# A change to a kernel

A Trainium2 kernel in raw Bass. Each change is traced through the code before it is run; then its result is given, and at the end why.

## The inputs

From the reference program:

~~~python
D_MODEL = 1024
BATCH = 1
SEQ = 256
DEPTH = 1
D_MIX = D_MODEL
RWKV_WIDTH = D_MIX // 2
RWKV_HEAD_DIM = 64
RWKV_HEADS = RWKV_WIDTH // RWKV_HEAD_DIM
DECAY_LORA = 64
ICLR_LORA = 64
GATE_LORA = 128
GLA_V_WIDTH = D_MIX - RWKV_WIDTH
GLA_HEADS = 4
GLA_DV = GLA_V_WIDTH // GLA_HEADS
GLA_DK = GLA_DV // 2
GLA_K_WIDTH = GLA_HEADS * GLA_DK
GLA_GATE_LORA = 16
GLA_TAU = 16.0
GLA_CHUNK = 16
N_GROUPS = 4
EXPERTS_PER_GROUP = 8
N_EXPERTS = N_GROUPS * EXPERTS_PER_GROUP
TOP_K = 2
D_EXPERT = 512
MOE_BLOCK = 128
RMS_EPS = 1e-6
RWKV_GN_EPS = 64e-5
RWKV_SPLITS = (RWKV_WIDTH, RWKV_WIDTH, RWKV_WIDTH, DECAY_LORA, DECAY_LORA, ICLR_LORA, ICLR_LORA, GATE_LORA)
GLA_SPLITS = (GLA_K_WIDTH, GLA_K_WIDTH, GLA_V_WIDTH, GLA_GATE_LORA, GLA_GATE_LORA, GLA_V_WIDTH)
RWKV_COLS = sum(RWKV_SPLITS)
D_IN_PROJ = RWKV_COLS + sum(GLA_SPLITS)
DEPTH_2 = 2
GRID_W = 64
CTX_LEN = 256
HEAD_DIM = 64
A_HEADS = 8
A_KV_HEADS = 2
A_GROUP = A_HEADS // A_KV_HEADS
B_HEADS = 4
C_GROUPS = 4
def setup_inputs(seed=0):
    out = dict(first_inputs(seed))
    for name, value in second_inputs(seed + 1).items():
        if name != "x":
            out[name + "_2"] = value
    return out
def setup_inputs(seed=0):
    import zlib
    import numpy as np
    out = dict(_drawn_inputs(seed))
    spreads = {}
    factors = {'rw_w2_f': 2.878,
     'rw_w2_b': 5.372,
     'rw_a0_b': 3.223,
     'rw_k_k': 2.775,
     'rw_ln_b': 8.0,
     'moe_b_coarse': 5.755,
     'moe_b_fine': 4.007,
     'norm_g_2': 2.901,
     'qk_g_2': 8.0,
     'diff_lam_2': 5.869,
     'diff_subln_g_2': 6.459}
    for name, (base, spread) in spreads.items():
        noise = np.random.default_rng([zlib.crc32(name.encode()), seed]).standard_normal(out[name].shape)
        drawn = base * np.exp(spread * noise) if base else spread * noise
        out[name] = jnp.asarray(drawn.astype(out[name].dtype))
    for name, factor in factors.items():
        out[name] = (out[name] * factor).astype(out[name].dtype)
    return out
~~~

## The kernel

This version passes the check below. Parts that the changes do not touch are left out, as marked.

~~~python
from contextlib import ExitStack
import math
import numpy as np
import concourse.bass as bass
from concourse import mybir
F32 = mybir.dt.float32
F32R = mybir.dt.float32r
BF16 = mybir.dt.bfloat16
U16 = mybir.dt.uint16
ACT = mybir.ActivationFunctionType
ALU = mybir.AluOpType
AX_X = mybir.AxisListType.X
P = 128
D = 1024
KT = D // P
TX = 256
T2 = 2 * TX
RW = 512
NCH = RW // P
HD = 64
NG = 4
EPG = 8
NE = NG * EPG
DE = 512
DFF = 2816
NMOD = 9
RMS_EPS = 1e-6
GN_EPS = 64e-5
KAPPA = math.exp(-0.5)
TAU = 16.0
SLAB = 2048
NSLOT = 9
FB = 256
FT = FB // P
S_WIN = 0
N_WIN = 14
S_ADA = S_WIN + N_WIN
N_ADA = 2 * NMOD * D // FB
S_WOUT = S_ADA + N_ADA
S_MOE = S_WOUT + 4
B_MOE = NE * DE // FB
S_LAYER = S_MOE + 3 * B_MOE
B_FFN = DFF // FB
L_FFN0 = 0
L_WIN = 3 * B_FFN
L_MERGE = L_WIN + 11
L_WOUT = L_MERGE + 18
L_FFN1 = L_WOUT + 4
N_LAYER = L_FFN1 + 3 * B_FFN
NSLABS = S_LAYER + 2 * N_LAYER
SMALL = [("ln1", 8), ("mu", 15), ("w0", 8), ("a0", 8), ("kk", 4), ("ka", 4), ("rk", 4), ("lnw", 4),
         ("lnb", 4), ("gb", 4), ("gn", 4), ("ln2", 8), ("lnf", 8), ("rb", 36), ("ng", 48), ("qkg", 8),
         ("sub", 2), ("lam", 8), ("bada", 144), ("c", 16), ("eps", 3)]
MIXP = [("router", 288), ("w2", 512), ("a2", 512), ("g2", 512), ("gw2", 256)]
ATTC = [("cs", 1024), ("c128", 128), ("s128", 128), ("cos", 256), ("sin", 256)]
KEEPC = [("ident", 128), ("o1024", 128), ("o128", 128), ("bo64", 128), ("rot", 128)]
MASKC = [("mask4", 1024), ("level", 1792), ("reset", 1024)]
ADA_KK, ADA_PREP, ADA_MAT, ADA_GLA, ADA_GMAT = 4, 12, 1, 8, 2
def places(layout):
    at, out = 0, {}
    for name, n in layout:
        out[name] = (at, n)
        at += n
    return out, at
def build(nc, slabs, xT, ctxT, small, mixp, attc, keepc, maskc, out):
    SM, NSM = places(SMALL)
    MP, NMP = places(MIXP)
    CA, NCA = places(ATTC)
    CK, NCK = places(KEEPC)
    CM, NCM = places(MASKC)
    ctx = ExitStack()
    with ctx:
        def sb(name, n):
            return ctx.enter_context(nc.sbuf_tensor(name, [P, n], F32))
# ... lines 75 to 88 left out
        def over(name, base, first, n):
            return nc.alloc_sbuf_tensor_at(name, [P, n], F32R, offset=base + 4 * first)
# ... lines 91 to 94 left out
        W_WHI = KT * T2 + 3 * 2 * FT * T2
        whi = over("whi", wk_at, W_WHI, 3 * SLAB)
        W_FS = W_WHI + 3 * SLAB
        bank = [ctx.enter_context(nc.psum_tensor(f"bank{i}", [P, 512], F32)) for i in range(8)]
        def v3(t, off, a, b):
            return t[:, off:off + a * b].rearrange("p (a b) -> p a b", b=b)
        def v4(t, off, a, b, c):
            return t[:, off:off + a * b * c].rearrange("p (a b c) -> p a b c", b=b, c=c)
        def v5(t, off, a, b, c, d):
            return t[:, off:off + a * b * c * d].rearrange("p (a b c d) -> p a b c d", b=b, c=c, d=d)
        XT = v3(xt_, 0, KT, T2)
        HT = v3(ht_, 0, KT, T2)
        AC = v3(ac_, 0, KT, T2)
        MOD = v4(mods, 0, 2, 72, 2)
        IDENT = keep[:, CK["ident"][0]:CK["ident"][0] + P]
        O1024 = keep[:, CK["o1024"][0]:CK["o1024"][0] + P]
        O128 = keep[:, CK["o128"][0]:CK["o128"][0] + P]
        BO64 = keep[:, CK["bo64"][0]:CK["bo64"][0] + P]
        ROT = keep[:, CK["rot"][0]:CK["rot"][0] + P]
        def pc(name, i=0, n=1):
            o = SM[name][0] + i
            return par[:, o:o + n]
        def b3(b, a=None):
            return bank[b][:, :].rearrange("p (a b) -> p a b", a=a)
        def mp(name):
            return wk[:, MP[name][0]:MP[name][0] + MP[name][1]]
        W_P = NMP
        PT_ = v3(wk, W_P, 20, TX)
        W_KK = W_P + 20 * TX
        KK = v3(wk, W_KK, 4, TX)
        W_KR = W_KK + 1024
        KR = v5(wk, W_KR, 4, 2, 2, P)
        W_BT = W_KR + 2048
        BT = v3(wk, W_BT, 4, TX)
        W_KH = W_BT + 1024
        KH = v3(wk, W_KH, 4, TX)
        W_VT = W_KH + 1024
        VT = v3(wk, W_VT, 2, RW)
        W_Y = W_VT + 1024
        YT = v3(wk, W_Y, 4, TX)
        W_KDS = W_Y + 1024
        KDS = v3(wk, W_KDS, 4, TX)
        W_TAIL = W_KDS + 1024
        W1 = wk[:, W_TAIL:W_TAIL + 512]
        SA = wk[:, W_TAIL + 512:W_TAIL + 1024]
        ST = v3(wk, W_TAIL + 1024, 4, HD)
        BTK = wk[:, W_TAIL + 1280:W_TAIL + 1792]
        KHK = wk[:, W_TAIL + 1792:W_TAIL + 2304]
        MT = v3(ac_, 0, 8, 512)
        TI = [v3(ht_, 512 * g, 4, P) for g in range(2)]
        TTI = [v3(ht_, 1024 + 512 * g, 4, P) for g in range(2)]
        X1 = [v3(ht_, 2048 + 512 * g, 4, P) for g in range(2)]
        AO = [v3(ht_, 3072 + 512 * g, 4, P) for g in range(2)]
        SG_, C_, CI_, CX_ = (v3(ac_, 1024 * i, 4, TX) for i in range(4))
        E2_ = v3(ht_, 0, 4, TX)
        CR = tiny[:, 0:4]
        OMKA = tiny[:, 4:8]
        NCST = NCM // 2
        cbf = cst[:, 0:NCST].bitcast(BF16)
        MASK4 = cbf[:, CM["mask4"][0]:CM["mask4"][0] + 1024].rearrange("p (d n) -> p d n", d=2)
        LEVEL = cbf[:, CM["level"][0]:CM["level"][0] + 1792].rearrange("p (d l n) -> p d l n", d=2, l=7)
        RESET = cbf[:, CM["reset"][0]:CM["reset"][0] + 1024]
        def p_tile(i):
            return PT_[:, i, :] if i < 20 else XT[:, i - 20, TX:T2]
        GV = XT[:, 0:4, TX:T2]
        GOG = XT[:, 4:8, TX:T2]
        U_, AB_, GC_, GCI_ = (v3(ac_, 1024 * i, 4, TX) for i in range(4))
        GE1, GE3 = (v3(ht_, 1024 * i, 4, TX) for i in range(2))
        QH = v3(wk, W_KR, 4, TX)
        KG = v3(wk, W_KR + 1024, 4, TX)
        DT = v5(wk, W_BT, 2, 2, 4, P)
        OT = v3(wk, W_VT, 4, TX)
        VG = v3(wk, W_TAIL, 2, 512)
        KGT = v4(wk, W_TAIL + 1024, 2, 2, P)
        STG = v4(wk, W_TAIL + 1536, 2, 2, P)
        CRG = tiny[:, 8:12]
        CEN, SQM, RSM, TB = (v3(ac_, 1024 * i, 4, TX) for i in range(4))
        MIX = v3(ht_, 0, 8, TX)
        SIL = v3(ht_, 2048, 4, TX)
        RSG = v3(ht_, 3072, 4, TX)
        W_R = 8192
        LG = v3(wk, W_R, 2, 36)
        RT = [v3(wk, W_R + 128 + 64 * i, 2, NE) for i in range(8)]
        RC = [v3(wk, W_R + 700 + 8 * i, 2, NG) for i in range(4)]
        R1 = [wk[:, W_R + 760 + 2 * i:W_R + 762 + 2 * i] for i in range(8)]
        COMB = v3(rs, 0, 2, NE)
        HHI = v3(hhi, 0, KT, T2)
        HLO = v3(hlo, 0, KT, T2)
        FHI = [v3(fhl, 2 * FT * T2 * i, FT, T2) for i in range(3)]
        FLO = [v3(fhl, 2 * FT * T2 * i + FT * T2, FT, T2) for i in range(3)]
        FS = [wk[:, W_FS + T2 * i:W_FS + T2 * (i + 1)] for i in range(2)]
        CBS = [wk[:, W_FS + 2 * T2 + TX * i:W_FS + 2 * T2 + TX * (i + 1)] for i in range(3)]
        DG = v3(wk, W_FS + 2 * T2 + 3 * TX, 2, P)
        QK = v3(wk, 0, 13, T2)
        VA = v3(wk, 6656, 4, P)
        VB = v3(wk, 7168, 4, 512)
        UC = v3(wk, 9216, 4, 512)
        YC = v3(wk, 11264, 4, T2)
        SQ = [wk[:, 13312 + 512 * i:13824 + 512 * i] for i in range(2)]
        RQ = [wk[:, 14336 + 512 * i:14848 + 512 * i] for i in range(2)]
        RTMP = [wk[:, 15360 + TX * i:15360 + TX * (i + 1)] for i in range(2)]
        FTM = [wk[:, 16128 + 512 * i:16640 + 512 * i] for i in range(2)]
        PR = [[ac_[:, 1024 * q + 512 * m:1024 * q + 512 * m + 512] for m in range(2)] for q in range(2)]
        PTR = [[v3(ac_, 2048 + 1024 * q + 512 * m, 4, P) for m in range(2)] for q in range(2)]
        GS = [QK[:, 9 + i, :] for i in range(2)]
        GTMP = [QK[:, 11 + i, :] for i in range(2)]
        ca = {n: cst[:, o:o + k] for n, (o, k) in CA.items()}
        CS = ca["cs"].rearrange("p (a b) -> p a b", a=2)
        AMOD = v3(tiny, 16, 8, 2)
        GMOD = v3(tiny, 32, 8, 2)
        NM = tiny[:, 48:52]
        RSUM = tiny[:, 52:56]
        RREC = tiny[:, 56:60]
        LAMV = tiny[:, 60:64]
        LAME = tiny[:, 64:66]
        NLAM = tiny[:, 66:67]
        SUBS = tiny[:, 68:69]
        CSIL = v3(tiny, 72, 8, 2)
        SROW = [wk[:, W_TAIL - 0 + 2304 - 0 + 256 * i:W_TAIL + 2304 + 256 * (i + 1)] for i in range(2)]
        sems = {}
        def sem(name):
            return sems[name]
        for name in (
# ... lines 218 to 223 left out
            sems[name] = ctx.enter_context(nc.semaphore("s_" + name))
        for g in range(2):
            for name in ("ao", "x1", "x1c", "tb", "tu"):
                sems[f"{name}{g}"] = ctx.enter_context(nc.semaphore(f"s_{name}{g}"))
        ld = [ctx.enter_context(nc.semaphore(f"s_slab{i}")) for i in range(NSLOT)]
        def slab(n):
            return ring[:, (n % NSLOT) * SLAB:(n % NSLOT + 1) * SLAB]
        def whi_of(rel):
            return whi[:, (rel % 3) * SLAB:(rel % 3 + 1) * SLAB]
        def wlo_of(n):
            return wlo[:, (n % NSLOT) * SLAB:(n % NSLOT + 1) * SLAB]
        def slab_wait(eng, n, i=None, turns=0):
            value = 16 * (n // NSLOT + 1)
            eng.wait_ge(ld[n % NSLOT], value if i is None else i * (16 * turns) + value)
        def at(base, i, step):
            return base if i is None else i * step + base
        def wait_at(eng, s, base, i=None, step=0):
            if i is None:
                if base > 0:
                    eng.wait_ge(s, base)
            else:
                assert base > 0
                eng.wait_ge(s, i * step + base)
        PH = []
        pairs = drains = splits = 0
        for which in range(5):
            T = [TX, T2, T2, T2, TX][which]
# ... lines 251 to 259 left out
            splits += 3 * nb
        def gate_slab(b):
            return max(3 * b - 1, 0)
        def down_slab(ph, b):
            return 3 * b + 4 if b < ph["nb"] - 1 else 3 * b + 2
        def ffn_walk(ph, loop, step):
            pre, un, turns = ph["pre"], ph["unroll"], ph["turns"]
            for b in range(pre):
                step(b, None)
            with loop(0, turns) as i:
                for b in range(pre, pre + un):
                    step(b, i)
            for b in range(pre + un * turns, ph["nb"]):
                step(b, None)
        def jobs(l):
            nq = T2 // P if l == 0 else TX // P
            return [(k, j, q) for k in "ab" for j in range(4) for q in range(nq)]
        def qk_tiles(l):
            tq = T2 if l == 0 else TX
            return ([(j, j // 2, j % 2, tq, 0) for j in range(4)] + [(4, 2, 0, T2, 1)]
                    + [(5 + j, 3 + j // 2, j % 2, tq, 2) for j in range(4)]
                    + [(9 + j, 5 + j // 2, j % 2, T2, 3) for j in range(4)])
# ... lines 282 to 323 left out
        def _(pe):
            owed = [0]
            def used(n):
                owed[0] += n
            def group(o, pairs, signal=None):
                last = None
                for k, (a, b) in enumerate(pairs):
                    last = pe.matmul(o, a, b, start=k == 0, stop=k == len(pairs) - 1)
                    if k == 0 and owed[0] and len(pairs) > 1:
                        last.then_inc(sem("slab_used"), owed[0])
                        owed[0] = 0
                if signal is not None:
                    last.then_inc(sem(signal), 1)
            def norm(n, T):
                for j in range(KT):
                    pe.wait_ge(sem("sq"), KT * n + j + 1)
                    mm = pe.matmul(bank[7][:, 0:T], O1024, AC[:, j, 0:T], start=j == 0, stop=j == KT - 1)
                mm.then_inc(sem("ss"), 1)
            def w8(n, half):
                s = slab(n).rearrange("p (k c) -> p k c", k=KT)
                return [s[:, k, half * P:(half + 1) * P] for k in range(KT)]
            ada_n = [0]
            def ada_t(n):
                pe.wait_ge(sem("adr"), n + 1)
                for h in range(2):
                    t = pe.transpose(bank[6 + n % 2][:, 256 + 2 * h:258 + 2 * h],
                                     SROW[n % 2][0:2, h * P:(h + 1) * P], IDENT[0:2, 0:2])
                t.then_inc(sem("adt"), 1)
# ... lines 352 to 526 left out
            for j in range(4):
                mm = pe.matmul(b3(j // 2, 2)[:, j % 2, :], BO64, YT[:, j, :], start=True, stop=True)
            mm.then_inc(sem("ym"), 1)
            pe.wait_ge(sem("ysq"), 1)
            for j in range(4):
                mm = pe.matmul(b3(2 + j // 2, 2)[:, j % 2, :], BO64, SQM[:, j, :], start=True, stop=True)
            mm.then_inc(sem("yv"), 1)
            pe.wait_ge(sem("ybon"), 1)
            for j in range(4):
                mm = pe.matmul(b3(j // 2, 2)[:, j % 2, :], BO64, TB[:, j, :], start=True, stop=True)
            mm.then_inc(sem("ybc2"), 1)
            for j in range(4):
                mm = pe.matmul(b3(4 + j // 2, 2)[:, j % 2, :], mp("g2")[:, j * P:(j + 1) * P], p_tile(14),
                               start=True, stop=True)
            mm.then_inc(sem("yg"), 1)
            pe.wait_ge(sem("gsq"), 1)
            for j in range(4):
                mm = pe.matmul(b3(2 + j // 2, 2)[:, j % 2, :], O128, SQM[:, j, :], start=True, stop=True)
            mm.then_inc(sem("gss"), 1)
            ada(N_ADA - ada_n[0])
            pe.wait_ge(sem("mixr"), 1)
            for n in range(4):
                slab_wait(pe, S_WOUT + n)
                for half in range(2):
                    group(b3(n, 2)[:, half, :], [(w, MIX[:, k, :]) for k, w in enumerate(w8(S_WOUT + n, half))],
                          "wo" if half else None)
                used(1)
# ... lines 554 to 556 left out
            for tt in range(2):
                group(bank[tt][:, 0:36], [(HT[:, k, tt * P:(tt + 1) * P], router[:, k, :]) for k in range(KT)],
                      "lg" if tt else None)
            pe.wait_ge(sem("rout2"), 1)
            def ffn(ph):
                T, s0, q0, m0, w0, nd = ph["T"], ph["s0"], ph["q0"], ph["m0"], ph["w0"], ph["nd"]
                un = ph["unroll"]
                nbk = 2 if ph["moe"] else 4
                def expert(e, i):
                    wait_at(pe, sem("dg"), e + 1, i, un // 2)
                    if i is not None or e:
                        wait_at(pe, sem("cb"), e, i, un // 2)
                    for tt in range(2):
                        mm = pe.matmul(bank[6][:, tt * P:(tt + 1) * P], O1024, DG[:, tt, :], start=True, stop=True)
                    mm.then_inc(sem("cbm"), 1)
                def halves(rel, k, c0, parts):
                    c = slice(c0, c0 + P)
                    return (whi_of(rel).rearrange("p (k c) -> p k c", k=parts)[:, k, c],
                            wlo_of(s0 + rel).rearrange("p (k c) -> p k c", k=parts)[:, k, c])
                def first_layer(b, i, rel, bank0, read, signal):
                    wait_at(pe, sem("wlo"), w0 + rel + 1, i, 3 * un)
                    for ft in range(FT):
                        wait_at(pe, sem(read), q0 + 2 * b + ft - 1, i, 2 * un)
                        pairs3 = []
                        for k in range(KT):
                            hi, lo = halves(rel, k, ft * P, KT)
                            pairs3 += [(hi, HHI[:, k, 0:T]), (hi, HLO[:, k, 0:T]), (lo, HHI[:, k, 0:T])]
                        group(bank[bank0 + ft][:, 0:T], pairs3, signal)
                    used(1)
                def down(b, i):
                    rel = down_slab(ph, b)
                    wait_at(pe, sem("wlo"), w0 + rel + 1, i, 3 * un)
                    wait_at(pe, sem("av"), q0 + 2 * b + 2, i, 2 * un)
                    per = KT // nd
                    for m in range(nd):
                        if b * nd + m >= nbk or i is not None:
                            wait_at(pe, sem("ad"), m0 + b * nd + m - nbk + 1, i, un * nd)
                        for j in range(m * per, (m + 1) * per):
                            pairs3 = []
                            for k in range(FT):
                                hi, lo = halves(rel, k, j * P, FT)
                                fh, fl = FHI[b % 3][:, k, 0:T], FLO[b % 3][:, k, 0:T]
                                pairs3 += [(hi, fh), (hi, fl), (lo, fh)]
                            group(bank[4 + m % nbk][:, (j % per) * T:(j % per + 1) * T], pairs3,
                                  "dd" if j % per == per - 1 else None)
                    used(1)
                def step(b, i):
                    if ph["moe"] and b % 2 == 0:
                        expert(b // 2, i)
                    first_layer(b, i, gate_slab(b), 0, "sl", "gg")
                    first_layer(b, i, gate_slab(b) + 1, 2, "fm", "uu")
                    if b or i is not None:
                        down(b - 1, i)
                pe.wait_ge(sem("hl"), ph["h0"] + KT)
                ffn_walk(ph, pe.Fori, step)
                down(ph["nb"] - 1, None)
            ffn(PH[0])
            norm(2, TX)
            for l in range(2):
# ... lines 616 to 621 left out
                pe.wait_ge(sem("lam"), l + 1)
                pe.matmul(bank[7][:, 0:2], BO64, LAMV[:, 0:2], start=True, stop=True).then_inc(sem("lamd"), 1)
                tiles = qk_tiles(l)
                q0 = 13 * l
                def project(i):
                    t, s, half, T, _ = tiles[i]
                    if half == 0:
                        slab_wait(pe, sl0 + L_WIN + s)
                    if i >= 2:
                        pe.wait_ge(sem("qn"), q0 + i - 1)
                    group(bank[i % 2][:, 0:T], [(w, HT[:, k, 0:T]) for k, w in enumerate(w8(sl0 + L_WIN + s, half))],
                          "qp")
                    if half:
# ... lines 635 to 642 left out
                def square(i):
                    T = tiles[i][3]
                    pe.wait_ge(sem("qs"), q0 + i + 1)
                    pe.matmul(bank[2 + i % 2][:, 0:T], BO64, SQ[i % 2][:, 0:T], start=True, stop=True
                              ).then_inc(sem("qss"), 1)
                def rotate(i):
                    pe.wait_ge(sem("qn"), q0 + i + 1)
                    if i >= 2:
                        pe.wait_ge(sem("qd"), q0 + i - 1)
                    pe.matmul(bank[4 + i % 2][:, 0:TX], ROT, QK[:, tiles[i][0], 0:TX], start=True, stop=True
                              ).then_inc(sem("qr"), 1)
# ... lines 654 to 681 left out
                def four2(n):
                    pe.wait_ge(sem("f1c"), f0 + n + 1)
                    if n >= 2:
                        pe.wait_ge(sem("f2c"), f0 + n - 1)
                    group(bank[2 + n % 2][:, 0:TX], [(ca["c128"], FTM[n % 2][:, 0:TX]),
                                                     (ca["s128"], FTM[n % 2][:, TX:T2])], "f2")
                pe.wait_ge(sem("qd"), q0 + 13)
                for n in range(nu):
                    g, part = n % 4, n // 4
# ... lines 691 to 700 left out
                def scores(n):
                    kind, j, q = js[n]
                    if n >= 2:
                        pe.wait_ge(sem("ex"), 2 * (j0 + n - 1))
                    for m in range(2):
                        lo = 64 * m
                        k0 = 0 if q < 2 else TX
                        qt, kt = (j, 4) if kind == "a" else (5 + j, 9 + j)
                        mm = pe.matmul(bank[2 * (n % 2) + m][:, k0:T2], QK[lo:lo + 64, qt, q * P:(q + 1) * P],
                                       QK[lo:lo + 64, kt, k0:T2], start=True, stop=True)
                        mm.then_inc(sem("sc"), 1)
                tr0 = 48 * l
                def tr_index(n):
                    na = min(n, len(js) // 2)
                    return tr0 + 2 * na + (n - na)
                def turns_of(n):
                    kind, j, q = js[n]
                    pe.wait_ge(sem("pn"), j0 + n + 1)
                    for m in range(2 if kind == "a" else 1):
                        x = tr_index(n) + m
                        if x >= 2:
                            pe.wait_ge(sem("trc"), x - 1)
                        for kt in range(0 if q < 2 else 2, 4):
                            t = pe.transpose(bank[4 + x % 2][:, kt * P:(kt + 1) * P],
                                             PR[n % 2][m][:, kt * P:(kt + 1) * P], IDENT)
                        t.then_inc(sem("tr"), 1)
# ... lines 727 to 789 left out
        def _(act):
            steps = [0]
            def then(ins):
                steps[0] += 1
                ins.then_inc(sem("act_step"), 1)
                act.wait_ge(sem("act_step"), steps[0])
            def split_slab(ph, rel, i=None):
                n, un = ph["s0"] + rel, ph["unroll"]
                slab_wait(act, n, i, 3 * un // NSLOT)
                wait_at(act, sem("slab_used"), n - 2, i, 3 * un)
                act.activation(whi_of(rel), slab(n), ACT.Copy).then_inc(sem("whi"), 1)
            def norm(n, T, ph=None):
                if n == 0:
# ... lines 803 to 823 left out
            def ada(k):
                for n in range(ada_n[0], ada_n[0] + k):
                    act.wait_ge(sem("adm"), n + 1)
                    if n >= 2:
                        act.wait_ge(sem("adt"), n - 1)
                    act.activation(SROW[n % 2][0:2, :], bank[6 + n % 2][0:2, 0:FB], ACT.Copy).then_inc(sem("adr"), 1)
                ada_n[0] += k
            act.wait_ge(sem("consts"), 64)
            norm(0, TX)
            act.activation(CSIL[:, :, :].rearrange("p a b -> p (a b)"), pc("c", 0, 16), ACT.Silu).then_inc(sem("silc"), 1)
            for n in range(N_WIN):
                act.wait_ge(sem("proj"), n + 1)
                o = PT_[:, 2 * n:2 * n + 2, :] if n < 10 else XT[:, 2 * n - 20:2 * n - 18, TX:T2]
                act.activation(o, b3(n % 4, 2), ACT.Copy).then_inc(sem("projc"), 1)
            ada(ADA_KK)
            act.wait_ge(sem("shifted"), 1)
# ... lines 840 to 847 left out
            for d in range(2):
# ... lines 849 to 863 left out
                act.activation(BTK, bank[0][:, :], ACT.Copy)
                act.activation(KHK, bank[1][:, :], ACT.Copy).then_inc(sem("ktrc"), 1)
                for step in range(2):
                    u = 2 * d + step
                    ada(ADA_MAT)
                    for lv in range(1, 7):
                        for g in range(2):
                            act.wait_ge(sem(f"x1{g}"), 7 * u + lv + 1)
                            act.activation(X1[g], b3(3 * g, 4), ACT.Copy).then_inc(sem(f"x1c{g}"), 1)
                        ada(1)
                    act.wait_ge(sem("w1"), u + 1)
# ... lines 875 to 878 left out
                    act.wait_ge(sem("sa"), u + 1)
                    act.activation(SA, bank[1][:, :], ACT.Copy, scale=-1.0).then_inc(sem("sac"), 1)
            act.wait_ge(sem("gu2"), 1)
            then(act.activation(AB_, U_, ACT.Abs))
# ... lines 883 to 896 left out
            act.wait_ge(sem("gtr"), 2)
            act.activation(KGT.rearrange("p a b c -> p (a b c)"), bank[4][:, :], ACT.Copy).then_inc(sem("gtrc"), 1)
            ada(ADA_GMAT)
            for par in range(2):
                act.wait_ge(sem("go"), par + 1)
                for tt in range(2):
                    ins = act.activation(OT[:, par:4:2, tt * P:(tt + 1) * P], b3(par, 4)[:, 2 * tt:2 * tt + 2, :],
                                         ACT.Copy)
                ins.then_inc(sem("goc"), 1)
            act.activation(SIL, GOG, ACT.Silu).then_inc(sem("gsil"), 1)
# ... lines 907 to 922 left out
            def ffn(ph):
                T, q0, un = ph["T"], ph["q0"], ph["unroll"]
                def silu(b, ft, i):
                    q = q0 + 2 * b + ft
                    wait_at(act, sem("gg"), q + 1, i, 2 * un)
                    wait_at(act, sem("av"), q - 1, i, 2 * un)
                    act.activation(FS[ft][:, 0:T], bank[ft][:, 0:T], ACT.Silu).then_inc(sem("sl"), 1)
                def high(b, ft, i):
                    wait_at(act, sem("fm"), q0 + 2 * b + ft + 1, i, 2 * un)
                    act.activation(FHI[b % 3][:, ft, 0:T], FS[ft][:, 0:T], ACT.Copy).then_inc(sem("fh"), 1)
                def step(b, i):
                    if ph["moe"] and b % 2 == 0:
                        e = b // 2
                        wait_at(act, sem("cbm"), e + 1, i, un // 2)
                        act.activation(CBS[e % 3], bank[6][:, 0:TX], ACT.Copy).then_inc(sem("cb"), 1)
                    silu(b, 0, i)
                    silu(b, 1, i)
                    if b < ph["nb"] - 1:
                        split_slab(ph, gate_slab(b + 1), i)
                        split_slab(ph, gate_slab(b + 1) + 1, i)
                    high(b, 0, i)
                    high(b, 1, i)
                    split_slab(ph, down_slab(ph, b), i)
                if ph["moe"]:
                    act.wait_ge(sem("rout2"), 1)
                act.wait_ge(sem("hn"), 16 + ph["hn"])
                for j in range(KT):
                    act.activation(HHI[:, j, 0:T], HT[:, j, 0:T], ACT.Copy).then_inc(sem("hh"), 1)
                ffn_walk(ph, act.Fori, step)
            ffn(PH[0])
            norm(2, TX)
            for l in range(2):
# ... lines 955 to 960 left out
                tiles = qk_tiles(l)
                q0, v0 = 13 * l, 9 * l
                for i in range(14):
                    if i < 13:
                        T = tiles[i][3]
                        act.wait_ge(sem("qp"), q0 + i + 1)
                        wait_at(act, sem("qss"), q0 + i - 1)
                        act.activation(SQ[i % 2][:, 0:T], bank[i % 2][:, 0:T], ACT.Square).then_inc(sem("qs"), 1)
                    if i == 4:
                        act.wait_ge(sem("vt"), v0 + 1)
                        act.activation(VA, b3(6, 4), ACT.Copy).then_inc(sem("vtc"), 1)
                    if i >= 1:
                        T = tiles[i - 1][3]
                        act.wait_ge(sem("qss"), q0 + i)
                        wait_at(act, sem("qn"), q0 + i - 2)
                        act.activation(RQ[(i - 1) % 2][:, 0:T], bank[2 + (i - 1) % 2][:, 0:T], ACT.Sqrt,
                                       bias=pc("eps", 0)).then_inc(sem("qsd"), 1)
                ev = 1
                for dst, nt in ((VB, 4), (UC, tq // P)):
                    for ss in range(2):
                        for tp in range(nt // 2):
                            act.wait_ge(sem("vt"), v0 + ev + 1)
                            act.activation(dst[:, 2 * tp:2 * tp + 2, ss * TX:(ss + 1) * TX], b3(6 + ev % 2, 2), ACT.Copy
                                           ).then_inc(sem("vtc"), 1)
                            ev += 1
                f0 = 8 * l
                for n in range(4 * (tq // TX)):
                    act.wait_ge(sem("f1"), f0 + n + 1)
                    wait_at(act, sem("f2"), f0 + n - 1)
                    act.activation(FTM[n % 2], bank[n % 2][:, :], ACT.Copy).then_inc(sem("f1c"), 1)
                js = jobs(l)
                j0, tr0 = 32 * l, 48 * l
                def tr_index(n):
                    na = min(n, len(js) // 2)
                    return tr0 + 2 * na + (n - na)
                def exps(n):
                    act.wait_ge(sem("nmx"), j0 + n + 1)
                    if n >= 2:
                        act.wait_ge(sem("tr"), tr_index(n - 1))
                    k0 = 0 if js[n][2] < 2 else TX
                    for m in range(2):
                        c = 2 * (n % 2) + m
                        act.activation(PR[n % 2][m][:, k0:T2], bank[c][:, k0:T2], ACT.Exp, bias=NM[:, c:c + 1],
                                       scale=HD ** -0.5, accum_out=RSUM[:, c:c + 1]).then_inc(sem("ex"), 1)
# ... lines 1005 to 1034 left out
        def _(dve):
            steps = [0]
            def then(ins):
                steps[0] += 1
                ins.then_inc(sem("dve_step"), 1)
                dve.wait_ge(sem("dve_step"), steps[0])
            tt_, ts_, stt = dve.tensor_tensor, dve.tensor_scalar, dve.scalar_tensor_tensor
            def split_slab(ph, rel, i=None):
                n, un = ph["s0"] + rel, ph["unroll"]
                wait_at(dve, sem("whi"), ph["w0"] + rel + 1, i, 3 * un)
                slab_wait(dve, n, i, 3 * un // NSLOT)
                tt_(wlo_of(n), slab(n), whi_of(rel).bitcast(F32), ALU.subtract).then_inc(sem("wlo"), 1)
# ... lines 1047 to 1069 left out
            def ada(k):
                ada_due[0] += k
                for n in range(ada_n[0], ada_due[0] - (ada_due[0] < N_ADA)):
                    dve.wait_ge(sem("adt"), n + 1)
                    bias = pc("bada", 2 * n, 2).rearrange("p (a b) -> p a b", b=1)
                    tt_(mods[:, 4 * n:4 * n + 4].rearrange("p (a b) -> p a b", b=2),
                        bank[6 + n % 2][:, 256:260].rearrange("p (a b) -> p a b", b=2),
                        bias.to_broadcast([P, 2, 2]), ALU.add).then_inc(sem("modc"), 1)
                    ada_n[0] += 1
# ... lines 1079 to 1082 left out
            SH = v3(ac_, 0, 15, TX)
# ... lines 1084 to 1106 left out
            def carry(out_, ci, g):
                ci4 = ci.rearrange("p a (t n) -> p a t n", t=2)
                g4 = g.rearrange("p a (t n) -> p a t n", t=2)
                o = out_.rearrange("p (a b) -> p a b", b=1)
                then(tt_(o, ci4[:, :, 0, P - 1:P], g4[:, :, 1, 0:1], ALU.add))
                return tt_(o, o, ci4[:, :, 1, 0:1], ALU.subtract)
# ... lines 1113 to 1238 left out
            def b1(r, n):
                return r.rearrange("p (a b) -> p a b", b=1).to_broadcast([P, 2, n])
            def first(out_, values, best, eq, count):
                n = out_.shape[2]
                then(tt_(eq, values, b1(best, n), ALU.is_equal))
                for tt in range(2):
                    ins = dve.tensor_tensor_scan(count[:, tt, :], RESET[:, 1:1 + n], eq[:, tt, :], 0.0, ALU.mult, ALU.add)
                then(ins)
                then(stt(out_, count, 1.0, eq, ALU.is_equal, ALU.mult))
# ... lines 1248 to 1269 left out
            def spread(e, i, step):
                for tt in range(2):
                    c = tt * NE + e
                    flat = COMB.rearrange("p a b -> p (a b)")
                    w = flat[:, c:c + 1] if i is None else flat[:, bass.ds(i * step + c, 1)]
                    ins = ts_(DG[:, tt, :], IDENT, w, 1024.0, ALU.mult, ALU.mult)
                ins.then_inc(sem("dg"), 1)
            def ffn(ph):
                T, q0, m0, nd, moe = ph["T"], ph["q0"], ph["m0"], ph["nd"], ph["moe"]
                un = ph["unroll"]
                nbk = 2 if moe else 4
                def product(b, ft, i):
                    q = q0 + 2 * b + ft
                    s = FS[ft][:, 0:T]
                    wait_at(dve, sem("sl"), q + 1, i, 2 * un)
                    if moe:
                        tt_(s, s, CBS[b // 2 % 3], ALU.mult).then_inc(sem("moe_s"), 1)
                        wait_at(dve, sem("moe_s"), 2 * b + ft + 1, i, 2 * un)
                    wait_at(dve, sem("uu"), q + 1, i, 2 * un)
                    tt_(s, s, bank[2 + ft][:, 0:T], ALU.mult).then_inc(sem("fm"), 1)
                def low(b, ft, i):
                    q = q0 + 2 * b + ft
                    wait_at(dve, sem("fh"), q + 1, i, 2 * un)
                    tt_(FLO[b % 3][:, ft, 0:T], FS[ft][:, 0:T], FHI[b % 3][:, ft, 0:T].bitcast(F32), ALU.subtract
                        ).then_inc(sem("av"), 1)
                def down(b, i):
                    for m in range(nd):
                        wait_at(dve, sem("dd"), m0 + b * nd + m + 1, i, nd * un)
                        per = KT // nd
                        o = AC[:, m * per:(m + 1) * per, 0:T]
                        s = b3(4 + m % nbk, per)
                        (tt_(o, o, s, ALU.add) if b else dve.tensor_copy(o, s)).then_inc(sem("ad"), 1)
                def step(b, i):
                    if moe and b % 2 == 0:
                        e = b // 2
                        if e < NE - 1:
                            wait_at(dve, sem("cbm"), e + 1, i, un // 2)
                            spread(e + 1, i, un // 2)
                        wait_at(dve, sem("cb"), e + 1, i, un // 2)
                    if b < ph["nb"] - 1:
                        split_slab(ph, gate_slab(b + 1), i)
                    product(b, 0, i)
                    product(b, 1, i)
                    if b < ph["nb"] - 1:
                        split_slab(ph, gate_slab(b + 1) + 1, i)
                    low(b, 0, i)
                    low(b, 1, i)
                    if b or i is not None:
                        down(b - 1, i)
                    split_slab(ph, down_slab(ph, b), i)
                for j in range(KT):
                    dve.wait_ge(sem("hh"), ph["h0"] + j + 1)
                    tt_(HLO[:, j, 0:T], HT[:, j, 0:T], HHI[:, j, 0:T].bitcast(F32), ALU.subtract
                        ).then_inc(sem("hl"), 1)
                if moe:
                    spread(0, None, 0)
                ffn_walk(ph, dve.Fori, step)
                down(ph["nb"] - 1, None)
                dve.wait_ge(sem("ad"), m0 + nd * ph["nb"])
            def add_gated(l, k, T, src, half_):
                for half in range(T // TX):
                    c = slice(half * TX, (half + 1) * TX)
                    for j in range(KT):
                        ins = stt(XT[:, j, c], src[:, j, c], GMOD[:, j, half:half + 1], XT[:, j, c], ALU.mult, ALU.add)
                return ins
# ... lines 1335 to 1338 left out
            for l in range(2):
                tq = T2 if l == 0 else TX
                lam_init = 0.8 - 0.6 * math.exp(-0.3 * l)
                for which, n in ((0, 3 + 3 * l), (1, 4 + 3 * l)):
                    norm(n, T2, PH[1 + 2 * l] if which == 0 else None)
                    if which == 0:
                        ffn(PH[1 + 2 * l])
                        then(ts_(GMOD, MOD[:, l, 16:24, :], 0.5, None, ALU.mult))
                        add_gated(l, 0, T2, AC, True).then_inc(sem("xr"), 1)
                lm = pc("lam", 4 * l, 4).rearrange("p (a b) -> p a b", b=2)
                tt_(LAMV[:, 0:2].rearrange("p (a b) -> p a b", b=1), lm[:, :, 0:1], lm[:, :, 1:2], ALU.mult
# ... lines 1350 to 1354 left out
                tiles = qk_tiles(l)
                q0 = 13 * l
                for i in range(14):
                    if i < 13:
                        t, _, _, T, row = tiles[i]
                        r = RQ[i % 2][:, 0:T]
                        dve.wait_ge(sem("qsd"), q0 + i + 1)
                        then(dve.reciprocal(r, r))
                        stt(QK[:, t, 0:T], bank[i % 2][:, 0:T], pc("qkg", 4 * l + row), r, ALU.mult, ALU.mult
                            ).then_inc(sem("qn"), 1)
                    if i:
                        t = tiles[i - 1][0]
                        x = QK[:, t, 0:TX]
                        dve.wait_ge(sem("qr"), q0 + i)
                        tt_(RTMP[i % 2], bank[4 + (i - 1) % 2][:, 0:TX], ca["sin"], ALU.mult)
                        then(tt_(x, x, ca["cos"], ALU.mult))
# ... lines 1371 to 1378 left out
                def maxima(n):
                    k0 = 0 if js[n][2] < 2 else TX
                    for m in range(2):
                        c = 2 * (n % 2) + m
                        dve.wait_ge(sem("sc"), 2 * (j0 + n) + m + 1)
                        ins = dve.tensor_reduce(NM[:, c:c + 1], bank[c][:, k0:T2], AX_X, ALU.max, negate=True)
                    then(ins)
                    c = slice(2 * (n % 2), 2 * (n % 2) + 2)
                    ts_(NM[:, c], NM[:, c], HD ** -0.5, None, ALU.mult).then_inc(sem("nmx"), 1)
# ... lines 1388 to 1401 left out
                def result(n):
                    kind, j, q = js[n]
                    dve.wait_ge(sem("pv"), j0 + n + 1)
                    dve.tensor_copy(QK[:, j if kind == "a" else 5 + j, q * P:(q + 1) * P], bank[6 + n % 2][:, 0:P]
                                    ).then_inc(sem("pvc"), 1)
# ... lines 1407 to 1439 left out
                then(ts_(GMOD, MOD[:, l, 64:72, :], 0.5, None, ALU.mult))
                add_gated(l, 2, tq, AC, True).then_inc(sem("xr"), 1)
def _cols(w, c0, n):
    out = np.zeros((P, KT, FB), np.float32)
    out[:, :, 0:n] = w[:, c0:c0 + n].reshape(KT, P, n).transpose(1, 0, 2)
    return out.reshape(P, SLAB)
def _rows(w, r0):
    return w[r0:r0 + FB].reshape(FT, P, D).transpose(1, 0, 2).reshape(P, SLAB)
def _chan(v):
    v = np.asarray(v, np.float32)
    return v.reshape(-1, P).T
def _masks():
    s, t = np.meshgrid(np.arange(P), np.arange(P), indexing="ij")
    strict, incl = (s < t) * 1.0, (s <= t) * 1.0
    mask4 = np.stack([np.concatenate([m[0], m[1], m[0], m[1]], 1) for m in ((strict, incl), (strict.T, incl.T))], 1)
    level = []
    for lv in range(7):
        same = (s >> (lv + 1)) == (t >> (lv + 1))
        level.append(same & ((s >> lv) % 2 == 0) & ((t >> lv) % 2 == 1))
    level = np.stack([np.stack([m * 1.0 for m in level], 1), np.stack([m.T * 1.0 for m in level], 1)], 1)
    reset = np.ones((P, 1024))
    reset[:, ::P] = 0
    return np.concatenate([mask4.reshape(P, -1), level.reshape(P, -1), reset], 1).astype(np.uint16) * np.uint16(0x3f80)
def _kept():
    eye = np.eye(P)
    block = np.kron(np.eye(2), np.ones((HD, HD))) / HD
    rot = np.zeros((P, P))
    for h in range(2):
        for i in range(32):
            a, b = 64 * h + i, 64 * h + 32 + i
            rot[b, a] = -1.0
            rot[a, b] = 1.0
    return np.concatenate([eye, np.full((P, P), 1 / D), np.full((P, P), 1 / P), block, rot], 1).astype(np.float32)
def _attention_consts():
# ... lines 1474 to 1484 left out
    col = np.tile(np.arange(grid_w, dtype=np.float32), rows)
    ang = np.concatenate([row[:, None] * inv, col[:, None] * inv], -1)
    cos, sin = (np.tile(f(ang).T, (4, 1)) for f in (np.cos, np.sin))
    return np.concatenate([cs, np.cos(b) * norm, -np.sin(b) * norm, cos, sin], 1).astype(np.float32)
def _slabs(g):
# ... lines 1490 to 1503 left out
    for n in range(4):
        out[S_WOUT + n] = _cols(g["w_out"][0], n * FB, FB)
    def block_slabs(at, nb, b, gate, up, down):
        first = at + max(3 * b - 1, 0)
        out[first], out[first + 1] = gate, up
        out[at + 3 * b + (4 if b < nb - 1 else 2)] = down
# ... lines 1510 to 1538 left out
def _small(g):
    SM, n = places(SMALL)
    out = np.zeros((P, n), np.float32)
    def put(name, v):
        o, k = SM[name]
        out[:, o:o + k] = v
# ... lines 1545 to 1554 left out
    put("rb", np.tile(np.concatenate([g["moe_b_coarse"][0], g["moe_b_fine"][0]])[None], (P, 1)))
    put("ng", _chan(g["norm_g_2"]))
    put("qkg", np.tile(g["qk_g_2"].reshape(8, HD).T, (2, 1)))
    put("sub", g["diff_subln_g_2"].T)
    put("lam", np.tile(g["diff_lam_2"].reshape(8, HD).T, (2, 1)))
# ... lines 1560 to 1580 left out
def _turned(x):
    return np.ascontiguousarray(x[0].reshape(TX, KT, P).transpose(2, 1, 0))
def kernel(**inputs):
# ... lines 1584 to 1591 left out
    args = [nc.dram_tensor(n, a.shape, mybir.dt.from_np(a.dtype), kind="ExternalInput").ap() for n, a in arrays.items()]
    args.append(nc.dram_tensor("out", (P, KT, TX), F32, kind="ExternalOutput").ap())
# ... lines 1594 to 1598 left out
~~~

## The check

Each version is built for the chip and then run in the instruction-level simulator with its race detector on. The run must end, and the outputs must be finite and agree with the reference within bounds. A version can fail by a data race, a semaphore race, a deadlock, NaN or inf, wrong values, a read of memory that it has not written, or a refusal by the build. The simulator fills memory that was never written with NaN and refuses most reads of bytes that still belong to an earlier tile. The race detector takes semaphore waits and drains, with what follows from them, as order. Queue order serves between TensorE's matmuls and transposes, except in the row-tile case below; on another engine it does not order a compute instruction's write after an earlier compute instruction's read, whatever the distance. It also counts as data races, when nothing orders them, two engines on one PSUM bank and 32-partition quadrant, reads included; two matmuls from different row tiles of one tiling mode into one bank and quadrant; and two Pool instructions in which different Q7 cores both read or both write the same 16 partitions, the cores being counted from each operand's start partition. A wait on an engine's compute instruction covers its earlier compute instructions. Most reads of SBUF or PSUM bytes last written under another tensor's name are refused, padding included.

## Change 1, to the kernel above

~~~diff
--- before.py
+++ after.py
@@ -561,13 +561,12 @@
             def ffn(ph):
                 T, s0, q0, m0, w0, nd = ph["T"], ph["s0"], ph["q0"], ph["m0"], ph["w0"], ph["nd"]
                 un = ph["unroll"]
-                nbk = 2 if ph["moe"] else 4
                 def expert(e, i):
                     wait_at(pe, sem("dg"), e + 1, i, un // 2)
                     if i is not None or e:
                         wait_at(pe, sem("cb"), e, i, un // 2)
                     for tt in range(2):
-                        mm = pe.matmul(bank[6][:, tt * P:(tt + 1) * P], O1024, DG[:, tt, :], start=True, stop=True)
+                        mm = pe.matmul(bank[3][:, TX + tt * P:TX + (tt + 1) * P], O1024, DG[:, tt, :], start=True, stop=True)
                     mm.then_inc(sem("cbm"), 1)
                 def halves(rel, k, c0, parts):
                     c = slice(c0, c0 + P)
@@ -589,15 +588,15 @@
                     wait_at(pe, sem("av"), q0 + 2 * b + 2, i, 2 * un)
                     per = KT // nd
                     for m in range(nd):
-                        if b * nd + m >= nbk or i is not None:
-                            wait_at(pe, sem("ad"), m0 + b * nd + m - nbk + 1, i, un * nd)
+                        if b * nd + m >= 4 or i is not None:
+                            wait_at(pe, sem("ad"), m0 + b * nd + m - 4 + 1, i, un * nd)
                         for j in range(m * per, (m + 1) * per):
                             pairs3 = []
                             for k in range(FT):
                                 hi, lo = halves(rel, k, j * P, FT)
                                 fh, fl = FHI[b % 3][:, k, 0:T], FLO[b % 3][:, k, 0:T]
                                 pairs3 += [(hi, fh), (hi, fl), (lo, fh)]
-                            group(bank[4 + m % nbk][:, (j % per) * T:(j % per + 1) * T], pairs3,
+                            group(bank[4 + m % 4][:, (j % per) * T:(j % per + 1) * T], pairs3,
                                   "dd" if j % per == per - 1 else None)
                     used(1)
                 def step(b, i):
@@ -934,14 +933,15 @@
                     if ph["moe"] and b % 2 == 0:
                         e = b // 2
                         wait_at(act, sem("cbm"), e + 1, i, un // 2)
-                        act.activation(CBS[e % 3], bank[6][:, 0:TX], ACT.Copy).then_inc(sem("cb"), 1)
+                        act.activation(CBS[e % 3], bank[3][:, TX:T2], ACT.Copy).then_inc(sem("cb"), 1)
                     silu(b, 0, i)
                     silu(b, 1, i)
                     if b < ph["nb"] - 1:
                         split_slab(ph, gate_slab(b + 1), i)
-                        split_slab(ph, gate_slab(b + 1) + 1, i)
                     high(b, 0, i)
                     high(b, 1, i)
+                    if b < ph["nb"] - 1:
+                        split_slab(ph, gate_slab(b + 1) + 1, i)
                     split_slab(ph, down_slab(ph, b), i)
                 if ph["moe"]:
                     act.wait_ge(sem("rout2"), 1)
@@ -1277,7 +1277,6 @@
             def ffn(ph):
                 T, q0, m0, nd, moe = ph["T"], ph["q0"], ph["m0"], ph["nd"], ph["moe"]
                 un = ph["unroll"]
-                nbk = 2 if moe else 4
                 def product(b, ft, i):
                     q = q0 + 2 * b + ft
                     s = FS[ft][:, 0:T]
@@ -1297,25 +1296,25 @@
                         wait_at(dve, sem("dd"), m0 + b * nd + m + 1, i, nd * un)
                         per = KT // nd
                         o = AC[:, m * per:(m + 1) * per, 0:T]
-                        s = b3(4 + m % nbk, per)
+                        s = b3(4 + m % 4, per)
                         (tt_(o, o, s, ALU.add) if b else dve.tensor_copy(o, s)).then_inc(sem("ad"), 1)
                 def step(b, i):
+                    if b < ph["nb"] - 1:
+                        split_slab(ph, gate_slab(b + 1), i)
                     if moe and b % 2 == 0:
                         e = b // 2
                         if e < NE - 1:
                             wait_at(dve, sem("cbm"), e + 1, i, un // 2)
                             spread(e + 1, i, un // 2)
                         wait_at(dve, sem("cb"), e + 1, i, un // 2)
-                    if b < ph["nb"] - 1:
-                        split_slab(ph, gate_slab(b + 1), i)
                     product(b, 0, i)
                     product(b, 1, i)
-                    if b < ph["nb"] - 1:
-                        split_slab(ph, gate_slab(b + 1) + 1, i)
                     low(b, 0, i)
                     low(b, 1, i)
                     if b or i is not None:
                         down(b - 1, i)
+                    if b < ph["nb"] - 1:
+                        split_slab(ph, gate_slab(b + 1) + 1, i)
                     split_slab(ph, down_slab(ph, b), i)
                 for j in range(KT):
                     dve.wait_ge(sem("hh"), ph["h0"] + j + 1)
~~~

### Trace

1. The diff, hunk by hunk.
- Hunk 1 (PE): `nbk` is removed. `expert` writes its two matmuls to `bank[3][:, TX + tt*P : TX + (tt+1)*P]`, columns 256..511, instead of `bank[6]`. Semaphores `dg`, `cb`, `cbm` keep their values.
- Hunk 2 (PE `down`): the bank is `4 + m % 4` and the wait is `ad >= m0 + b*nd + m - 3`, also in the MoE phase, which had 2.
- Hunk 3 (ACT): the `CBS[e % 3]` copy reads `bank[3][:, TX:T2]`. The split of `gate_slab(b+1)+1` moves after `high(b,0)` and `high(b,1)`.
- Hunk 4 (DVE): `nbk` is removed.
- Hunk 5 (DVE): `down` reads `b3(4 + m % 4, per)`. The split of `gate_slab(b+1)` moves to the top of `step`, and the split of `gate_slab(b+1)+1` moves after `down(b-1)`.

2. Who else uses bank 3 in the MoE phase. `PH[0]` has T = TX = 256. PE writes `bank[bank0 + ft][:, 0:T]` with bank0 = 2, so ft = 1 writes `bank[3][:, 0:256]`. DVE reads it in `product(b,1)`: `tt_(s, s, bank[2 + ft][:, 0:T], ALU.mult).then_inc(sem("fm"), 1)`. The new users are PE `expert` and the ACT copy, on columns 256..511, all 128 partitions. The Trainium skill, PSUM — Partial Sum Buffer, states that two engines on one bank and quadrant collide even at disjoint columns, reads included. Every pair of different engines on bank 3 therefore needs a semaphore order. The lines that set q0, m0, nd and unroll are left out; MoE is the first phase, so values below are counted from q0 = m0 = 0.

3. First trip, b = 0, e = 0. PE waits `dg >= 1`, writes bank 3 high half, `cbm` = 1. ACT waits `cbm >= 1`, copies, `cb` = 1. Is PE's up write of `bank[3][:, 0:256]` ordered after that ACT read? The up layer first does `wait_at(pe, sem("wlo"), w0 + rel + 1)` with rel = 1, then `fm >= q0 + 2*b + ft - 1`. For ft = 0 that is -1 and for ft = 1 it is 0; `wait_at` skips both because base is not above 0. Rel 0 and rel 1 are not split in any printed `step` (b = 0 splits rels 2, 3, 4), so they are split before the walk, in lines left out, ahead of the copy in ACT's program. `wlo >= 2` thus carries nothing about the copy. The gate layer waits `wlo >= 1` and `sl >= -1`, `sl >= 0`, both skipped. No wait between `expert(0)` and the up group on bank 3 follows from `cb`. The ACT read and the PE write of bank 3 are unordered.

4. Middle trip, b = 2, e = 1. Is `expert(1)` ordered after DVE's read of bank 3 in `product(1,1)`? PE waits `dg >= 2`; `spread(1)` runs in DVE step 0, before `product(1,1)`. PE waits `cb >= 1`, which is the copy in ACT step 0. The instruction group ahead on PE is `down(0)` in step 1, with waits `wlo >= 4 + 1` (rel = `down_slab(0)` = 4, split at the end of DVE step 0) and `av >= 2` (`low(0,1)`, step 0). For `ad`, m < 4 at b = 0 takes no wait outside the hardware loop. The up layer of step 1 waited `fm >= 1` and `fm >= 2`, which are `product(0,0)` and `product(0,1)`. `product(1,1)` raises `fm` to 4, and PE first waits for `fm >= 4` at b = 2, ft = 1 (2*2 + 1 - 1 = 4), after `expert(1)`. So the PE write to bank 3 high half and the DVE read of its low half have no order.

5. The ACT copy at b = 2 against the others. The copy waits `cbm >= 2`. ACT's earlier `high(1,1)` waited `fm >= 4`, so DVE's `product(1,1)` is complete before the copy; that pair closes. DVE's `product(2,1)` follows `wait_at(dve, sem("cb"), e + 1)` = `cb >= 2`, which closes the other side. PE's up write at b = 2, ft = 1 waits `fm >= 4` only; ft = 0 waits `fm >= 3`, and `wlo` for rel 6 (`wlo >= 7`) is raised in DVE step 1 from ACT step 1's split. The gate waits `sl >= 3`, `sl >= 4` are the silus of step 1. All precede the copy of step 2 in ACT's program. The fault of step 3 recurs at every even b, through b = 62, e = 31 (B_MOE = 32*512/256 = 64 blocks).

6. Accumulation bits. `expert` uses `start=True`, which clears bits over all of bank 3. The same page says only bits are cleared, not data. PE issues `expert` before the up group opens, and the up group's `start` leaves the high-half data intact. Values survive; this yields no fault. Operands are fp32, 128 columns inside one bank, legal for PE and for ACT.

7. The `down` banks. With `m % 4` the bank for (b, m) was last used by (b-1, m) if nd = 4, whose read raises `ad` to (b-1)*4 + m + 1 = 4b + m - 3, equal to the wait. With per = 2 and T = 256 a bank holds 512 columns, which matches `b3(.., per)`. If nd were 2, the wait `ad >= 2b + m - 3` would be one block short; `per * T` = 4*256 would exceed a bank, so nd is at least 4 for T = 256, and nd itself is left out. Bank 6 is free now that `expert` has left it, and earlier ACT reads of banks 6 and 7 precede `rout2`-gated work in lines partly left out.

8. Split order. `whi` and `wlo` count by rel: w0 + rel + 1. In step b both ACT and DVE still split 3b+2, 3b+3, 3b+4 in that order (b = 0: 2, 3, 4; b = 1: 5, 6, 7), so counts match. The last step splits only 3*63 + 2 = 191.

9. Deadlock? ACT's split of n waits `slab_used >= n - 2`. In step b, rel 3b+2 needs s0 + 3b: PE signals this at the first matmul of the next group after the slab, here the up group of step b, whose waits are `wlo` for rel 3b (DVE step b-1) and `fm` of step b-1. DVE's top-of-step split waits `whi` for 3b+2, which ACT raises after `silu(b,·)`; these need `gg` from PE step b and `av` of step b-1. PE step b needs `dg` from DVE step b-2, and `down(b-2)` needs `ad` from DVE step b-2's `down(b-3)`. None depends on DVE step b. Rel 3b+3 needs PE's `down(b-1)` started: `wlo` for rel 3b+1 and `av >= 2b`, both from DVE step b-1. Rel 3b+4 needs PE's gate group of b+1 started: `wlo` for 3b+2, now at the top of DVE step b; `expert` there needs `dg` from an earlier step. `spread(e+1)` waits `cbm >= e+1`, raised at the start of PE step b. No cycle forms.

10. Weighing. The reordered splits and four-bank `down` hold on the printed lines. The move of `expert` into bank 3 leaves two unordered pairs: ACT's copy of `bank[3][:, TX:T2]` against PE's up write of `bank[3][:, 0:T]`, from b = 0, and `expert(1)` against `product(1,1)` at b = 2. Both lack a semaphore edge on every schedule. The forecast is a PSUM bank conflict reported as a data race early in the MoE phase.

Verdict before the run: it fails with a data race (chance of passing: 4 in 100).

### Result

The version failed with a data race.

~~~text
PsumBankConflict: PSUM bank conflict (core 0): PE WRITE(bank3) and the earlier Activation READ(bank3) both use PSUM bank 3, partitions 0-31, and nothing orders them: the earlier instruction is Activation instruction #233 and engine PE is only synchronized with Activation instructions through #232.
Prior Instruction I-12943 : ACT Activation wait:S[s_cbm]>=1 out=[dt.float32@wk_set+17408:[[18432, 128], [1, 256]]] in=[dt.float32@bank3_set+256:[[512, 128], [1, 256]], 0, 1, 0] func=ActivationFunctionType.Copy  update:S[s_cb]++1
Current Instruction I-2859 :  PE Matmult out=[dt.float32@bank3_set:[[512, 128], [1, 256]]] in=[dt.float32r@hhi_51_set:[[4096, 128], [1, 256]], dt.float32r@whi_53_set+2176:[[6144, 128], [1, 128]]] start_tensor_calc=True stop_tensor_calc=False tile_size=(128, 128) tile_position=(0, 0) 
~~~

## Trying a fix

Step 3 found it: Activation #233 (I-12943, `s_cbm>=1`) is the `CBS` copy, PE's I-2859 the up write, and PE knows Activation only through #232. That write needs `cb >= e + 1`. Step 4's `expert` write needs `fm >= q0 + 4 * e`. Both waits keep bank 3.

~~~diff
--- before.py
+++ after.py
@@ -566,4 +566,5 @@
                     if i is not None or e:
                         wait_at(pe, sem("cb"), e, i, un // 2)
+                    wait_at(pe, sem("fm"), q0 + 4 * e, i, 2 * un)
                     for tt in range(2):
                         mm = pe.matmul(bank[3][:, TX + tt * P:TX + (tt + 1) * P], O1024, DG[:, tt, :], start=True, stop=True)
@@ -577,4 +578,6 @@
                     for ft in range(FT):
                         wait_at(pe, sem(read), q0 + 2 * b + ft - 1, i, 2 * un)
+                        if ph["moe"] and b % 2 == 0 and bank0 + ft == 3:
+                            wait_at(pe, sem("cb"), b // 2 + 1, i, un // 2)
                         pairs3 = []
                         for k in range(KT):
~~~

The copy now precedes the up write, and `product(b-1,1)` precedes `expert(b//2)`. Neither wait closes a cycle: the copy needs only `cbm` and ACT's previous step, whose last split is released by the gate group; `fm` at 2b comes from DVE step b-1. The up group on bank 2 still releases its slab first. What remains is risk in left-out users of banks 6 and 7, and in the hardware loop's counts, which follow the existing steps. Chance of passing: 86 in 100.

The patched version passed the check.

The run confirms that both waits together clear the check; neither was tested alone, and no chip run was made. The patch cures the fault with real orderings and gives up the overlap of `expert` with the previous block's `product(b-1,1)`. The kept `cb` wait in `expert` is now redundant. "The up group on bank 2 still releases its slab first": its first matmul releases the gate group's slab.

## Why change 1 failed

The rule comes from the check and from the Trainium skill, PSUM — Partial Sum Buffer: two engines on one bank and quadrant collide even at disjoint columns, reads included. In the original kernel the copy read `bank[6]`, whose next PE writer, `expert`, waited on `cb`.

By that page a chip would be harmed when the accesses overlap: `PSUM_COLLISION`, status 1004, wrong data for the reader.

The trace in hindsight. Step 3 decided it. Its claim that rel 0 and rel 1 are split ahead of the copy rested on left-out lines; the message's synchronization count agrees with it.

Step 9 holds: `down(b-2)` runs in PE step b-1, ahead of step b's gate groups, and with nd = 4 its `ad` wait is met by `down(b-3)` in DVE step b-2.

Step 7 rested on left-out nd and bank 6 and 7 readers; step 2 assumed q0 = m0 = 0.

Step 4's second pair, `expert(1)` against `product(1,1)`, was never reported by a run; the patched version orders it with the `fm` wait in `expert`.

To carry over. When a matmul output moves into unused columns of a PSUM bank already in use, list every engine touching that bank and find an order, by one semaphore edge or a chain of them, for each cross-engine pair that shares a 32-partition quadrant, in both directions, first trip included; disjoint columns give no protection.
